# A change to a kernel

A Trainium2 kernel in Tile. Each change is traced through the code before it is run; then its result is given, and at the end why.

## The inputs

From the reference program:

~~~python
D_MODEL = 1024
BATCH = 1
SEQ = 512
DEPTH = 4
N_MIXERS = 3
D_FF = 4 * D_MODEL
Q_BLOCK = 128
ROPE_BASE = 10000.0
EPS = 1e-6
NEG_INF = -1e30
MLA_HEADS = 8
MLA_Q_RANK = 256
MLA_KV_RANK = 128
MLA_NOPE = 128
MLA_ROPE = 64
MLA_V = 128
SB_HEADS = 16
SB_HEAD_DIM = D_MODEL // SB_HEADS
RET_HEADS = 4
RET_KEY_DIM = D_MODEL // RET_HEADS
RET_VAL_DIM = 2 * D_MODEL // RET_HEADS
RET_CHUNK = 128
N_MLA_LAYERS = (DEPTH + 2) // 3
N_SB_LAYERS = (DEPTH + 1) // 3
N_RET_LAYERS = DEPTH // 3
DEPTH_2 = 1
HEAD_DIM = 64
ROPE_DIMS = HEAD_DIM // 4
ROPE_THETA = 500000.0
NORM_EPS = 1e-6
NEG_INF_2 = -1e30
NSA_HEADS = 8
NSA_KV_GROUPS = 2
NSA_Q_PER_KV = NSA_HEADS // NSA_KV_GROUPS
CMP_BLOCK = 32
CMP_STRIDE = 16
CMP_HIDDEN = 256
SLC_BLOCK = 64
SLC_TOPN = 16
FORCE_SCORE = 1e3
WIN = 512
NSA_QBLOCK = 64
DIL_PATTERNS = ((128, 1), (512, 4), (2048, 16))
DIL_GROUPS = len(DIL_PATTERNS)
DIL_HEADS_PER_GROUP = 4
DIL_WIDTH = DIL_HEADS_PER_GROUP * HEAD_DIM
DIL_BLOCK = 128
def setup_inputs(seed=0):
    out = dict(first_inputs(seed))
    for name, value in second_inputs(seed + 1).items():
        if name != "x":
            out[name + "_2"] = value
    return out
def setup_inputs(seed=0):
    import zlib
    import numpy as np
    out = dict(_drawn_inputs(seed))
    spreads = {}
    factors = {'mla_q_norm': 4.087,
     'ret_gn_g': 2.841,
     'norm1_g_2': 5.163,
     'nsa_q_norm_2': 8.0,
     'nsa_k_norm_2': 8.0,
     'cmp_pe_k_2': 8.0,
     'cmp_pe_v_2': 7.553,
     'dil_q_norm_2': 8.0,
     'dil_k_norm_2': 8.0,
     'norm2_g_2': 13.544}
    for name, (base, spread) in spreads.items():
        noise = np.random.default_rng([zlib.crc32(name.encode()), seed]).standard_normal(out[name].shape)
        drawn = base * np.exp(spread * noise) if base else spread * noise
        out[name] = __import__('jax').numpy.asarray(drawn.astype(out[name].dtype))
    for name, factor in factors.items():
        out[name] = (out[name] * factor).astype(out[name].dtype)
    return out
~~~

## The kernel

This version passes the check below. Parts that the changes do not touch are left out, as marked.

~~~python
import math
import numpy as np
import concourse.bass as bass
import concourse.tile as tile
from concourse import mybir
F32 = mybir.dt.float32
F32R = mybir.dt.float32r
BF = mybir.dt.bfloat16
I32 = mybir.dt.int32
U32 = mybir.dt.uint32
AF = mybir.ActivationFunctionType
OP = mybir.AluOpType
AX = mybir.AxisListType
PSUM = bass.MemoryType.PSUM
# ... lines 15 to 25 left out
def weave(*lists):
    items = []
    for li, l in enumerate(lists):
        for k, f in enumerate(l):
            items.append(((k + 0.5) / len(l), li, k, f))
    for it in sorted(items, key=lambda z: z[:3]):
        it[3]()
def along(*lists):
    items = []
    for li, l in enumerate(lists):
        total, at = sum(z[1] for z in l), 0.0
        for k, (f, n) in enumerate(l):
            items.append(((at + 0.5 * n) / total, li, k, f))
            at += n
    return [it[3] for it in sorted(items, key=lambda z: z[:3])]
class Net:
# ... lines 42 to 48 stand in the diff
        mm(out, l[0], r[1], start=False, stop=False)
        mm(out, l[1], r[0], start=False, stop=stop)
    def split(self, hi, lo, src, hi_eng="act", lo_eng="dve"):
        nc = self.nc
        if hi_eng == "act":
            nc.scalar.activation(hi, src, AF.Copy)
        else:
            nc.vector.tensor_copy(hi, src)
        if lo_eng == "dve":
            nc.vector.tensor_sub(lo, src, f32(hi))
        else:
            nc.gpsimd.tensor_sub(lo, src, f32(hi))
    def stage(self):
        self.sn += 1
        if self.wide and self.sn % 10 in (1, 4, 6, 9):
            return self.g.tile([128, 1024], F32, tag="mod", bufs=4, name="ug")
        if self.wide and self.sn % 10 in (2, 5, 8):
            return self.g.tile([128, 1024], F32, tag="y", bufs=4, name="uy")
        return self.g.tile([128, 1024], F32, tag="wst", bufs=3, name="wst")
    def wload(self, src, k, n, lo_eng="pool", x=None):
        nc = self.nc
        st = self.stage()
        nc.sync.dma_start(st[:, : k * n], src)
        if x is None:
            self.wn += 1
            x = self.wn % (3 + self.wxn) >= 3
        pool, bufs = (self.wx, self.wxn) if x and self.wxn else (self.g, 3)
        hi = pool.tile([128, 1024], F32R, tag="whi", bufs=bufs, name="whi")
        lo = pool.tile([128, 1024], F32R, tag="wlo", bufs=bufs, name="wlo")
        self.split(hi[:, : k * n], lo[:, : k * n], st[:, : k * n], "act", lo_eng)
        v = lambda t: t[:, : k * n].rearrange("p (k n) -> p k n", k=k)
        return v(hi), v(lo)
# ... lines 81 to 90 left out
        for _ in range(3):
# ... lines 92 to 98 left out
    def small(self, shape, tag, bufs=4, dt=F32):
        return self.g.tile(shape, dt, tag=tag, bufs=bufs, name=tag)
    def sumsq(self, src, acc, n=1024):
        j = self.g.tile([128, 512], BF, tag="junk", bufs=1, name="junk")
        self.nc.scalar.activation(j[:, :n], src, AF.Square, accum_out=acc)
    def ps(self):
        return self.pp.tile([128, 512], F32, tag="ps", bufs=2, name="ps")
    def tp(self):
        return self.pp.tile([128, 512], F32, tag="tp", bufs=2, name="tp")
    def row_bank(self):
        self.rn += 1
        return self.ps() if self.rn % 2 else self.tp()
    def acc(self):
        return self.pp.tile([128, 512], F32, tag="acc", bufs=4, name="acc")
    def transpose_into(self, src_blocks, hi, lo, bank=None):
        nc = self.nc
        p = self.acc() if bank is None else bank
        n = len(src_blocks)
        for j, s in enumerate(src_blocks):
            nc.tensor.transpose(p[:, j * 128 : (j + 1) * 128], s, self.ident)
        pv = p[:, : n * 128]
        if len(hi.shape) == 3:
            pv = pv.rearrange("p (n c) -> p n c", n=n)
        self.split(hi, lo, pv)
    def setup(self):
        nc, g, a = self.nc, self.g, self.a
        ident = g.tile([128, 128], F32, tag="ident", bufs=1, name="ident")
        nc.sync.dma_start(ident, a["ident"])
        self.ident = ident
# ... lines 128 to 131 left out
        m = g.tile([128, 1024], F32, tag="hnat", bufs=2, name="mtmp")[:, :256].rearrange("p (m c) -> p m c", m=2)
# ... lines 133 to 135 left out
        c = g.tile([128, 1024], F32, tag="hnat", bufs=2, name="c")[:, :8]
# ... lines 137 to 147 left out
    def rope_tables(self, col, signed):
        nc = self.nc
        cs = self.g.tile([128, 1024], F32, tag="mod", bufs=4, name="cs")
        cos, sin = cs[:, :512], cs[:, 512:]
        ia = self.g.tile([128, 1024], F32, tag="hnat", bufs=2, name="ia")
        kr = self.g.tile([128, 1024], F32, tag="hnat", bufs=2, name="kr")
# ... lines 154 to 158 left out
        for t, off, add in ((cos, 0.25, math.pi / 2), (sin, 0.0, 0.0)):
# ... lines 160 to 172 left out
        acc = g.tile([128, 1024], F32, tag="adacc", bufs=1, name="adacc")
        for k in range(8):
            st = g.tile([128, 1024], F32, tag="wst", bufs=3, name="wst")
# ... lines 176 to 180 left out
        b = g.tile([128, 1024], F32, tag="hnat", bufs=2, name="adb")
        nc.sync.dma_start(b, a["ada_b"][i, m : m + 1, :].to_broadcast([128, 1024]))
        out = g.tile([128, 1024], F32, tag="mod", bufs=4, name="mod")
        gi = {1: 0, 2: 1, 4: 2, 5: 3}.get(m)
        if gi is not None:
            ng = g.tile([128, 1024], F32, tag="ng", bufs=1, name="ng")
# ... lines 187 to 197 left out
    def new_hT(self):
        hi = self.g.tile([128, 8, 512], F32R, tag="hThi", bufs=1, name="hThi")
        lo = self.g.tile([128, 8, 512], F32R, tag="hTlo", bufs=1, name="hTlo")
        return hi, lo
    def pre_norm(self, t, A, B, hT, h=None, eng=("pool", "dve", "dve")):
# ... lines 203 to 206 left out
            h = self.g.tile([128, 1024], F32, tag="hnat", bufs=2, name="hnat")
# ... lines 208 to 212 left out
        sl = slice(t * 128, t * 128 + 128)
# ... lines 214 to 227 left out
    def mm_nat(self, lhs, unit, nk, evac, tail=8, lo_eng="pool", unit_k=2):
        nu = nk // unit_k
        nt = min(tail // unit_k, nu)
        for half in range(2):
# ... lines 232 to 250 left out
        with self.tc.tile_pool(name="ffn%d" % i, bufs=1) as p:
# ... lines 252 to 285 left out
                def lhs(k, t):
                    gh, gl = gs[c * FT + k]
                    sl = slice(t * 128, t * 128 + 128)
                    return gh[:, sl], gl[:, sl]
# ... lines 290 to 313 left out
        uv = self.g.tile([128, 1024], F32, tag="hnat", bufs=2, name="uv")
# ... lines 315 to 319 left out
    def pair(self, pool, tag, bufs, shape=(128, 512)):
        return (pool.tile(list(shape), F32R, tag=tag + "h", bufs=bufs, name=tag + "h"),
                pool.tile(list(shape), F32R, tag=tag + "l", bufs=bufs, name=tag + "l"))
    def mla(self, j, hT, done, mid):
        nc, a, tc = self.nc, self.a, self.tc
        scale = 192.0 ** -0.5
        with tc.tile_pool(name="mla%d" % j, bufs=1) as p:
            self.wx, self.wxn = p, 2
            cos, sin = self.rope_tables(0, True)
            gn = self.g.tile([128, 1024], F32, tag="ng", bufs=1, name="gn")
# ... lines 330 to 343 left out
                ln = self.g.tile([128, 1024], F32, tag="hnat", bufs=2, name="ln")
# ... lines 345 to 369 left out
            W, Q, KK, PE_, PR, PS = {}, {}, {}, {}, {}, {}
# ... lines 371 to 400 left out
            def rows(h):
                rs = slice(h % 2 * 64, h % 2 * 64 + 64)
                PS[h] = [None] * 4
                def row(t):
                    n = 128 * (t + 1)
                    m = max(n, 256)
                    sl = slice(t * 128, n)
                    qq, kk, qpe = Q[h], KK[h], PE_[h // 2]
                    ps = self.row_bank()
                    self.mm3(ps[:, :m], (qq[0][:, sl], qq[1][:, sl]), (kk[0][:, :m], kk[1][:, :m]), True, False)
                    self.mm3(ps[:, :m], (qpe[0][rs, sl], qpe[1][rs, sl]), (kpe[0][rs, :m], kpe[1][rs, :m]), False, False)
                    nc.tensor.matmul(ps[:, sl], self.identb, self.masks[:, 0], start=False, stop=True)
                    PS[h][t] = self.softmax_row(p, ps, t, scale)
                return [lambda t=t: row(t) for t in range(4)]
            def out(h):
                c0 = (h % 4) * 128
                v = V[h // 4]
                return self.attend(p, PS[h], lambda jj: (v[jj][:, 0, c0 : c0 + 128], v[jj][:, 1, c0 : c0 + 128]), oT[0][:, h], oT[1][:, h])
# ... lines 419 to 437 left out
            def lhs(k, t):
                sl = slice(t * 128, t * 128 + 128)
                return oT[0][:, k, sl], oT[1][:, k, sl]
            self.mm_nat(lhs, lambda half, u: a["mla_out"][j, half, u], 8, done)
            self.wx, self.wxn = None, 0
    def sb(self, j, hT, done, mid):
        nc, a, tc, g = self.nc, self.a, self.tc, self.g
        scale = 64.0 ** -0.5
        with tc.tile_pool(name="sb", bufs=1) as po:
            oTf = po.tile([128, 8, 512], F32, tag="oTf", bufs=1, name="oTf")
            with tc.tile_pool(name="sbi", bufs=1) as p:
# ... lines 449 to 451 left out
                V, QK, PS = {}, {}, {}
# ... lines 453 to 497 left out
                def out(h):
                    c0 = (h // 2 % 2) * 128
                    rs = slice(h % 2 * 64, h % 2 * 64 + 64)
                    v = V[h // 4]
                    return self.attend(p, PS[h], lambda jj: (v[jj // 2][:, jj % 2, 0, c0 : c0 + 128], v[jj // 2][:, jj % 2, 1, c0 : c0 + 128]),
                                       oTf[rs, h // 2], None, rs)
# ... lines 504 to 520 left out
        oT = [self.new_hT()]
# ... lines 522 to 526 left out
        def lhs(k, t):
            sl = slice(t * 128, t * 128 + 128)
            d = oT[k // 8]
            return d[0][:, k % 8, sl], d[1][:, k % 8, sl]
        self.mm_nat(lhs, unit, nk, done)
    def ret(self, j, hT, done, mid):
        nc, a, tc, g = self.nc, self.a, self.tc, self.g
        with tc.tile_pool(name="ret", bufs=1) as po:
            oTf = po.tile([128, 16, 512], F32, tag="oTf", bufs=1, name="oTf")
            cos, sin = self.rope_tables(1, False)
            with tc.tile_pool(name="reti", bufs=1) as p:
                GD, QK, V, SD, SG = {}, {}, {}, {}, {}
                def consts(h):
                    gd = g.tile([128, 1024], F32, tag="ng", bufs=1, name="gd")
# ... lines 541 to 552 left out
                        u = g.tile([128, 1024], F32, tag="hnat", bufs=2, name="u")
                        v = g.tile([128, 1024], F32, tag="hnat", bufs=2, name="v")
# ... lines 555 to 578 left out
                    def use(t, ps):
                        vt = g.tile([128, 2, 512], F32R, tag="y", bufs=4, name="v")
                        self.split(vt[:, 0], vt[:, 1], ps)
                        V[h][t] = vt
                    tokens(a["ret_vg"][j, 0, h], use)
                def gates(h):
                    SG[h] = [None] * 4
                    def use(t, ps):
                        s_ = p.tile([128, 512], F32, tag="sg", bufs=4, name="sg")
                        nc.scalar.activation(s_, ps, AF.Silu)
                        nc.gpsimd.tensor_mul(s_, s_, GD[h][0])
                        SG[h][t] = s_
# ... lines 591 to 601 left out
                        sf = g.tile([128, 1024], F32, tag="hnat", bufs=2, name="sf")
# ... lines 603 to 606 left out
                def out(h):
                    def tok(t):
                        ps = self.row_bank()
                        sd, v, sg = SD[h], V[h], SG[h][t]
# ... lines 611 to 617 left out
                    def tr(t):
                        sg = SG[h][t]
                        pt = self.acc()
# ... lines 621 to 635 left out
            with tc.tile_pool(name="reto", bufs=1) as p2:
                self.out_proj(oTf, 16, lambda half, u: a["ret_out"][j, half, u], done, p2)
    def softmax_row(self, p, ps, t, scale, gate=None):
# ... lines 639 to 647 left out
        nc.scalar.activation(e, ps, AF.Exp, bias=sm[:, 1:2], scale=scale, accum_out=sm[:, 2:3])
# ... lines 649 to 653 left out
    def attend(self, p, P, V, ohi, olo, rows=slice(0, 128), po=None, first=True, last=True):
        nc = self.nc
        st = {"po": po}
        pts = [None] * 4
        def tr(jj):
            n = 512 - 128 * jj
            if jj == 3:
                pt = self.pair(p, "pz", 1, (128, 256))
# ... lines 662 to 664 left out
            else:
                pt = self.pair(p, "pt", 2)
                pt = d = [z[:, :n] for z in pt]
            self.transpose_into([P[t][:, jj * 128 : (jj + 1) * 128] for t in range(jj, 4)], d[0], d[1])
            pts[jj] = pt
        def pv(jj):
            if st["po"] is None:
                st["po"] = [self.acc()]
            o = st["po"][0]
            self.mm3(o[:, min(jj, 2) * 128 :], V(jj), pts[jj], first and jj == 0, last and jj == 3)
        def fin():
            if last:
                o = st["po"][0][rows]
                if olo is None:
                    nc.scalar.activation(ohi, o, AF.Copy)
                else:
                    self.split(ohi, olo, o)
        return [lambda: tr(0), lambda: tr(1), lambda: (pv(0), tr(2)), lambda: (pv(1), tr(3)), lambda: pv(2), lambda: (pv(3), fin())]
    def bcast(self, src, n, tag="mod", bufs=4):
# ... lines 684 to 695 stand in the diff
            nc.vector.memset(ss, 64.0)
        nc.vector.reduce_sum(ss[:np_, :nh], V3(sq), axis=AX.X)
        r = self.rstd([ss[:, :nh]], nh, 64)[:np_]
# ... lines 699 to 712 stand in the diff
            w = self.wload(units[u], ku, n)
            for kk in range(ku):
                k = u * ku + kk
# ... lines 716 to 790 stand in the diff
                rm = p.tile([128, 1], F32, tag="rm", bufs=1, name="rm")
                nc.sync.dma_start(rm, a["rowmask"])
                gq = self.bcast(a["q_gain"], 512)
# ... lines 794 to 811 stand in the diff
                    self.split(vt[:, 0], vt[:, 1], ps)
                    V.append(vt)
                gates = p.tile([128, 4, 24], F32, tag="gates", bufs=1, name="gates")
                for t, ps in enumerate(self.natural(lhs, a["nsa_g"], 8, 24)):
                    nc.scalar.activation(gates[:, t], ps[:, :24], AF.Sigmoid)
                gc = gates[:, 0].rearrange("p (h b) -> p h b", b=3)[:, :, 0]
                nc.vector.tensor_scalar(gc, gc, rm[:, 0:1], None, op0=OP.mult)
                PS, PO = {}, {}
                def small(h):
                    pr, g_ = h // 2, h // 4
                    rs = slice(h % 2 * 64, h % 2 * 64 + 64)
                    Pc = []
                    def row(t):
                        ps = self.row_bank()
                        sl = slice(t * 128, t * 128 + 128)
                        self.mm3(ps[:, :32], (qT[0][rs, pr, sl], qT[1][rs, pr, sl]), (kc[0][rs, g_], kc[1][rs, g_]), True, False)
                        nc.tensor.matmul(ps[:, :32], self.identb, cmb[:, t], start=False, stop=True)
                        e = p.tile([128, 32], F32, tag="Pc", bufs=8, name="Pc")
                        self.gated_row(e, ps[:, :32], scale, gates[:, t, 3 * h : 3 * h + 1])
                        Pc.append(e)
                    def use():
                        pt = self.acc()
                        for t in range(4):
                            nc.tensor.transpose(pt[:32, t * 128 : t * 128 + 128], Pc[t], self.ident)
                        pct = tuple(z[:32] for z in self.pair(p, "pt", 2))
                        self.split(pct[0], pct[1], pt[:32])
                        PO[h] = [self.acc()]
                        self.mm3(PO[h][0], (vc[0][:, g_], vc[1][:, g_]), pct, True, False)
                    return [lambda t=t: row(t) for t in range(4)], use
                def rows(h, br):
                    pr, kx = h // 2, 2 * br + h // 4
                    rs = slice(h % 2 * 64, h % 2 * 64 + 64)
                    PS[h, br] = [None] * 4
                    def row(t):
                        n = 128 * (t + 1)
                        m = max(n, 256)
                        sl = slice(t * 128, n)
                        ps = self.row_bank()
                        self.mm3(ps[:, :m], (qT[0][rs, pr, sl], qT[1][rs, pr, sl]), (kT[0][rs, kx, :m], kT[1][rs, kx, :m]), True, False)
                        nc.tensor.matmul(ps[:, sl], self.identb, self.masks[:, 0], start=False, stop=True)
                        PS[h, br][t] = self.softmax_row(p, ps, t, scale, gates[:, t, 3 * h + 1 + br : 3 * h + 2 + br])
                    return [lambda t=t: row(t) for t in range(4)]
                def out(h, br):
                    c0 = (2 * br + h // 4) * 128
                    rs = slice(h % 2 * 64, h % 2 * 64 + 64)
                    return self.attend(p, PS[h, br], lambda jj: (V[jj][:, 0, c0 : c0 + 128], V[jj][:, 1, c0 : c0 + 128]),
                                       oT[rs, h // 2], None, rs, PO[h], False, br == 1)
                uses = {}
                for s in range(17):
                    L = []
                    if s >= 1:
                        h, br = divmod(s - 1, 2)
                        if br == 0:
                            uses[h]()
                        L.append(out(h, br))
                    if s < 16:
                        h, br = divmod(s, 2)
                        L.append(rows(h, br))
# ... lines 870 to 877 stand in the diff
        with tc.tile_pool(name="dil", bufs=1) as p:
            rp = p.tile([128, 4, 32], F32, tag="rp", bufs=1, name="rp")
            nc.sync.dma_start(rp, a["rope2"][5:9].rearrange("t p c -> p t c"))
            mk = p.tile([128, 8, 128], BF, tag="mk", bufs=1, name="mk")
            m = self.g.tile([128, 1024], F32, tag="hnat", bufs=2, name="m")
# ... lines 883 to 902 stand in the diff
                PS = {}
                def rows(hh):
                    rs = slice(hh * 64, hh * 64 + 64)
                    PS[hh] = [None] * 4
                    def row(b):
                        sl = slice(b * 128, b * 128 + 128)
                        q = lambda x: (qT[0][rs, x, sl], qT[1][rs, x, sl])
                        ps = self.row_bank()
                        self.mm3(ps, q(0), (kT[0][rs, 0], kT[1][rs, 0]), True, False)
                        for c in range(4):
                            nc.tensor.matmul(ps[:, c * 128 : c * 128 + 128], self.identb, mk[:, b - c + 3], start=False, stop=c == 3)
                        p2 = self.row_bank()
                        for x in (1, 2):
                            o2 = p2[:, x * 128 - 128 : x * 128]
                            self.mm3(o2, q(x), (kT[0][rs, x, sl], kT[1][rs, x, sl]), True, False)
                            nc.tensor.matmul(o2, self.identb, self.masks[:, 0] if x == 1 else mk[:, 7], start=False, stop=True)
                        sm = p.tile([128, 8], F32, tag="smd", bufs=4, name="smd")
                        nc.vector.reduce_max(sm[:, 0:1], ps, axis=AX.X)
                        nc.vector.reduce_max(sm[:, 1:2], p2[:, :256], axis=AX.X)
# ... lines 922 to 926 left out
                        nc.vector.tensor_add(sm[:, 6:7], sm[:, 4:5], sm[:, 5:6])
                        nc.vector.reciprocal(sm[:, 7:8], sm[:, 6:7])
                        nc.gpsimd.tensor_scalar(e0, e0, sm[:, 7:8], None, op0=OP.mult)
# ... lines 930 to 936 stand in the diff
                        if c == 0:
                            st["po"] = self.acc()
                        pt = self.pair(p, "pt", 2)
                        self.transpose_into([PS[hh][b][0][:, c * 128 : c * 128 + 128] for b in range(4)], pt[0], pt[1])
                        st["pt", c] = pt
                    def near2(c):
                        self.mm3(st["po"], (V[c][:, 0, 0:128], V[c][:, 1, 0:128]), st["pt", c], c == 0, False)
                    def far(x):
                        pt = self.pair(p, "pt", 2)
                        self.transpose_into([PS[hh][b][1][:, x * 128 - 128 : x * 128] for b in range(4)], pt[0], pt[1])
                        st["pt", x + 3] = pt
                    def far2(x):
                        pt = st["pt", x + 3]
                        for b in range(4):
                            sl = slice(b * 128, b * 128 + 128)
                            self.mm3(st["po"][:, sl], (V[b][:, 0, x * 128 : x * 128 + 128], V[b][:, 1, x * 128 : x * 128 + 128]), (pt[0][:, sl], pt[1][:, sl]), False, x == 2 and b == 3)
                        if x == 2:
# ... lines 954 to 1007 stand in the diff
                    sl = slice(half * 512, half * 512 + 512)
                    nc.vector.tensor_add(self.x[t][:, sl], ps, self.x[t][:, sl])
                    if half == 1:
                        if t == 0:
                            st["hT"] = self.new_hT()
# ... lines 1013 to 1016 left out
                mlhs = lambda k, t: (mT[0][:, k, t * 128 : t * 128 + 128], mT[1][:, k, t * 128 : t * 128 + 128])
                self.mm_nat(mlhs, lambda half, u: a["w_o"][half, u], 8, done)
        return st["h"], st["hT"]
    def peer(self, hn, hT):
        nc, a, tc, g = self.nc, self.a, self.tc, self.g
        X, NT, N = 64, 128, 384
        self.wide = True
        with tc.tile_pool(name="peer", bufs=1) as p, tc.tile_pool(name="peerd", bufs=1, space=bass.MemoryType.DRAM) as pd:
# ... lines 1025 to 1038 left out
            Q = {}
# ... lines 1040 to 1044 left out
                q = g.tile([128, 2, 512], F32R, tag="hnat", bufs=2, name="q")
# ... lines 1046 to 1061 left out
            def decode(t):
                B4 = [128, 4, 16, 16]
                sc, ci = sc4[:, t], ci4[:, t]
# ... lines 1065 to 1084 left out
                def look(c, f):
                    hs = slice(4 * f, 4 * f + 4)
                    eq = g.tile(B4, F32, tag="ng" if f else "adacc", bufs=1, name="eq")
# ... lines 1088 to 1090 left out
                def fin():
                    fl = lambda z: z.rearrange("p h k -> p (h k)")
# ... lines 1093 to 1108 left out
            SG = {}
# ... lines 1110 to 1115 left out
                oh = g.tile([128, 2, 4, 128], F32, tag="hnat", bufs=2, name="oh")
# ... lines 1117 to 1133 left out
            HS, W = {}, {}
# ... lines 1135 to 1174 left out
            at = p.tile([128, 128], F32, tag="at", bufs=1, name="at")
# ... lines 1176 to 1219 left out
            for k, i in enumerate(seq):
                step = []
# ... lines 1222 to 1246 left out
    def run(self):
        nc, tc, a = self.nc, self.tc, self.a
        with tc.tile_pool(name="g", bufs=1) as g, tc.tile_pool(name="pp", bufs=1, space=PSUM) as pp:
# ... lines 1250 to 1307 left out
def _units(w, ku, nb):
    K, N = w.shape
    return np.ascontiguousarray(
        w.reshape(K // (128 * ku), ku, 128, N // nb, nb).transpose(3, 0, 2, 1, 4)
    ).reshape(N // nb, K // (128 * ku), 128, ku * nb)
def _halves_swapped(w, d):
    K, N = w.shape
    return w.reshape(K, N // d, 2, d // 2)[:, :, ::-1].reshape(K, N)
def second_layout(n, o):
    w = n["w_in_2"]
    row = lambda v: np.ascontiguousarray(v).reshape(1, -1)
    o["norm1_g"], o["norm2_g"] = row(n["norm1_g_2"]), row(n["norm2_g_2"])
    cuts = np.cumsum([0, 512] + [128] * 6 + [24, 2304, 2048])
# ... lines 1321 to 1327 stand in the diff
    o["q_gain"] = row(np.tile(n["nsa_q_norm_2"], 8))
    kn = n["nsa_k_norm_2"]
    o["k_gain"] = row(np.concatenate([kn[1], kn[1], kn[2], kn[2]]))
    o["kc_gain"] = row(np.tile(kn[0], 2))
    pe, w1, w2 = [], [], []
    for z in "kv":
        e = n["cmp_pe_%s_2" % z]
        pe.append(np.concatenate([e[:16].T, e[16:].T], axis=0))
        v = n["cmp_w1_%s_2" % z].reshape(2, 4, 4, 64, 256)
        w1.append(v.transpose(1, 0, 3, 2, 4).reshape(4, 128, 1024))
# ... lines 1338 to 1348 stand in the diff
    o["peer_u"], o["peer_v"] = n["peer_u_2"], n["peer_v_2"]
    o["peer_uT"] = n["peer_u_2"].reshape(128, 128, 8, 128).transpose(0, 3, 2, 1).reshape(128, 128, 1024)
    inv = np.float32(500000.0) ** (-(np.arange(8, dtype=np.float32) * np.float32(2.0) / np.float32(16)))
    def tab(pos):
        ang = (pos.astype(np.float32)[:, None] * inv[None, :].astype(np.float32)).astype(np.float64)
        c, s = np.cos(ang), np.sin(ang)
        return np.concatenate([c, c, -s, s], axis=1).astype(np.float32)
    p = np.arange(128)
    cmp_pos = np.minimum(16 * p + 31, 16 * 31 + 31)
    o["rope2"] = np.stack([tab(128 * t + p) for t in range(4)] + [tab(cmp_pos)] + [tab(4 * p + b) for b in range(4)])
    nn = np.arange(32)
    tok = np.arange(512).reshape(4, 128, 1)
    o["cmask"] = np.where((16 * nn + 31 <= tok) & (nn < 31), 0, NEG).astype(np.float32)
    o["rowmask"] = (p >= 31).astype(np.float32).reshape(128, 1)
# ... lines 1363 to 1367 left out
def layout(inp):
# ... lines 1369 to 1384 left out
        pe.append(np.stack([_units(np.concatenate([z, z], 1), 8, 128)[0, 0] for z in (kp, ks)]))
# ... lines 1386 to 1394 left out
    kv = n["mla_w_kv_up"].reshape(2, 128, 8, 2, 128)
# ... lines 1396 to 1430 left out
~~~

## The check

Each version is built for the chip and then run in the instruction-level simulator with its race detector on. The run must end, and the outputs must be finite and agree with the reference within bounds. A version can fail by a data race, a semaphore race, a deadlock, NaN or inf, wrong values, a read of memory that it has not written, or a refusal by the build. The simulator fills memory that was never written with NaN and refuses most reads of bytes that still belong to an earlier tile. Tile gives a tile its slot at its first write; tiles of one tag take their slots in the order in which the code first writes them, while other ready work may be reordered; a deadlock over slots is found when the kernel is built.

## Change 1, to the kernel above

~~~diff
--- before.py
+++ after.py
@@ -42,7 +42,7 @@
     def __init__(self, tc, a, out, upto=99):
         self.tc, self.nc, self.a, self.out, self.upto = tc, tc.nc, a, out, upto
         self.wx, self.wxn, self.wn, self.rn = None, 0, 0, 0
-        self.wide, self.sn = False, 0
+        self.wide, self.sn, self.nn = False, 0, 0
     def mm3(self, out, l, r, start, stop):
         mm = self.nc.tensor.matmul
         mm(out, l[0], r[0], start=start, stop=False)
@@ -684,12 +684,17 @@
         t = self.g.tile([128, 1024], F32, tag=tag, bufs=bufs, name="bc")
         self.nc.sync.dma_start(t[:, :n], src.to_broadcast([128, n]))
         return t[:, :n]
+    def scratch(self):
+        self.nn += 1
+        if self.nn % 2:
+            self.sc = self.g.tile([128, 2, 512], F32, tag="hnat", bufs=2, name="nr")
+        return self.sc[:, 1 - self.nn % 2]
     def norm_rope(self, ps, n, gain, cs, np_=128):
         nc = self.nc
         nh = n // 64
         V3 = lambda t: t.rearrange("p (h d) -> p h d", d=64)
-        w = self.g.tile([128, 1024], F32, tag="hnat", bufs=2, name="nr")
-        sq, nat = w[:np_, 512 : 512 + n], w[:np_, :n]
+        w = self.scratch()
+        sq, nat = w[:np_, 256 : 256 + n], w[:np_, :n]
         nc.scalar.activation(sq, ps, AF.Square)
         ss = self.small([128, 8], "sm", 6)
         if np_ < 128:
@@ -699,14 +704,30 @@
         nc.vector.tensor_tensor(V3(nat), V3(ps), r[:, :, None].to_broadcast([np_, nh, 64]), op=OP.mult)
         nc.gpsimd.tensor_mul(nat, nat, gain)
         v = V3(nat)[:, :, 0:16]
-        A = w[:np_, 512 : 512 + nh * 16].rearrange("p (h d) -> p h d", d=16)
-        B = w[:np_, 640 : 640 + nh * 16].rearrange("p (h d) -> p h d", d=16)
+        A = w[:np_, 256 : 256 + nh * 16].rearrange("p (h d) -> p h d", d=16)
+        B = w[:np_, 384 : 384 + nh * 16].rearrange("p (h d) -> p h d", d=16)
         bc = lambda s, d: s[:, None, :].to_broadcast([np_, nh, d])
         nc.vector.tensor_tensor(A, v, bc(cs[:, 0:16], 16), op=OP.mult)
         nc.vector.tensor_tensor(B[:, :, 0:8], v[:, :, 8:16], bc(cs[:, 16:24], 8), op=OP.mult)
         nc.vector.tensor_tensor(B[:, :, 8:16], v[:, :, 0:8], bc(cs[:, 24:32], 8), op=OP.mult)
         nc.vector.tensor_tensor(v, A, B, op=OP.add)
         return nat
+    def by_token(self, lhs, jobs):
+        steps, later = [], []
+        def step(units, use, t, st):
+            if t == 0:
+                st["w"] = [self.wload(units[u], 4, 256, ("pool", "dve")[u]) for u in range(2)]
+            ps = self.acc()
+            for k in range(8):
+                w = st["w"][k // 4]
+                self.mm3(ps[:, :256], lhs(k, t), (w[0][:, k % 4], w[1][:, k % 4]), k == 0, k == 7)
+            later.append(use(t, ps[:, :256]))
+            if len(later) > 2:
+                later.pop(0)()
+        for units, use in jobs:
+            st = {}
+            steps += [lambda units=units, use=use, t=t, st=st: step(units, use, t, st) for t in range(4)]
+        return steps + [lambda: later.pop(0)(), lambda: later.pop(0)()]
     def natural(self, lhs, units, ku, n):
         pv = [self.acc() for _ in range(4)]
         for u in range(8 // ku):
@@ -716,75 +737,84 @@
                 for t in range(4):
                     self.mm3(pv[t][:, :n], lhs(k, t), (w[0][:, kk], w[1][:, kk]), k == 0, k == 7)
         return pv
-    def compress(self, p, pout, z, hT, cs):
-        nc, a = self.nc, self.a
-        pe = p.tile([128, 16], F32, tag="pe", bufs=1, name="pe")
-        nc.sync.dma_start(pe, a["cmp_pe"][z])
-        X = p.tile([128, 16, 2, 31], F32, tag="X", bufs=1, name="X")
-        for g_ in range(2):
+    def compress(self, pout, z, hT, cs, res):
+        nc, a, g = self.nc, self.a, self.g
+        st = {}
+        fl = lambda t: t.rearrange("p b n -> p (b n)")
+        def grouped(g_):
+            if g_ == 0:
+                st["c"] = c = g.tile([128, 1024], F32, tag=("adacc", "ng")[z], bufs=1, name="c")
+                nc.sync.dma_start(c[:, :16], a["cmp_pe"][z])
+                st["X"] = g.tile([128, 1024], F32, tag="mod", bufs=4, name="X")[:, :992].rearrange("p (q g n) -> p q g n", q=16, g=2)
             w = self.wload(a["z_cmp"][z, g_], 8, 128)
-            ps = self.acc()
+            ps = self.ps()
             for k in range(8):
                 self.mm3(ps, (w[0][:, k], w[1][:, k]), (hT[0][:, k], hT[1][:, k]), k == 0, k == 7)
             v = ps.rearrange("p (n q) -> p q n", q=16)
             for hf in range(2):
                 r = slice(hf * 64, hf * 64 + 64)
-                nc.vector.tensor_tensor(X[r, :, g_, :], v[r, :, hf : hf + 31], pe[r, :, None].to_broadcast([64, 16, 31]), op=OP.add)
-        Xs = self.pair(p, "Xs", 1, (128, 16, 62))
-        self.split(Xs[0].rearrange("p q n -> p (q n)"), Xs[1].rearrange("p q n -> p (q n)"), X.rearrange("p q g n -> p (q g n)"))
-        ph = self.ps()
-        for u in range(4):
+                nc.vector.tensor_tensor(st["X"][r, :, g_, :], v[r, :, hf : hf + 31], st["c"][r, :16, None].to_broadcast([64, 16, 31]), op=OP.add)
+            if g_ == 1:
+                Xs = [g.tile([128, 1024], F32R, tag="y", bufs=4, name="Xs")[:, :992] for _ in range(2)]
+                self.split(Xs[0], Xs[1], st["X"].rearrange("p q g n -> p (q g n)"))
+                st["Xs"] = [x.rearrange("p (q n) -> p q n", q=16) for x in Xs]
+        def hidden(u):
+            if u == 0:
+                st["ph"] = self.ps()
+            Xs, ph = st["Xs"], st["ph"]
             w = self.wload(a["cmp_w1"][z, u], 4, 256)
             for kk in range(4):
                 q = 4 * u + kk
                 self.mm3(ph[:62, :256], (Xs[0][:, q], Xs[1][:, q]), (w[0][:, kk], w[1][:, kk]), q == 0, q == 15)
-        hid = p.tile([62, 256], F32, tag="hid", bufs=1, name="hid")
-        nc.scalar.activation(hid, ph[:62, :256], AF.Gelu_apprx_tanh)
-        pt = self.ps()
-        for b in range(2):
-            nc.tensor.transpose(pt[:, b * 62 : b * 62 + 62], hid[:, b * 128 : b * 128 + 128], self.ident[:62, :62])
-        hs = self.pair(p, "hs", 1, (128, 2, 62))
-        fl = lambda t: t.rearrange("p b n -> p (b n)")
-        self.split(fl(hs[0]), fl(hs[1]), pt[:, :124])
-        w2 = self.wload(a["cmp_w2"][z], 2, 64)
-        po = self.ps()
-        for g_ in range(2):
+            if u == 3:
+                st["hid"] = hid = st["c"][:62, 256:512]
+                nc.scalar.activation(hid, ph[:62, :256], AF.Gelu_apprx_tanh)
+        def turn():
+            pt = self.ps()
             for b in range(2):
-                s = slice(g_ * 31, g_ * 31 + 31)
-                self.mm3(po[:31, g_ * 64 : g_ * 64 + 64], (hs[0][:, b, s], hs[1][:, b, s]), (w2[0][:, b], w2[1][:, b]), b == 0, b == 1)
-        if z == 1:
-            out = self.pair(pout, "vc", 1, (32, 2, 128))
-            zs = p.tile([32, 2, 2, 64], F32, tag="zs", bufs=1, name="zs")
-            nc.vector.memset(zs, 0.0)
+                nc.tensor.transpose(pt[:, b * 62 : b * 62 + 62], st["hid"][:, b * 128 : b * 128 + 128], self.ident[:62, :62])
+            st["hs"] = hs = self.pair(pout, "hs", 1, (128, 2, 62))
+            self.split(fl(hs[0]), fl(hs[1]), pt[:, :124])
+        def second():
+            hs = st["hs"]
+            w2 = self.wload(a["cmp_w2"][z], 2, 64)
+            po = self.ps()
+            for g_ in range(2):
+                for b in range(2):
+                    s = slice(g_ * 31, g_ * 31 + 31)
+                    self.mm3(po[:31, g_ * 64 : g_ * 64 + 64], (hs[0][:, b, s], hs[1][:, b, s]), (w2[0][:, b], w2[1][:, b]), b == 0, b == 1)
+            dup = st["c"][:32, 512:768].rearrange("p (g d e) -> p g d e", g=2, d=2)
+            nc.vector.memset(dup, 0.0)
+            if z == 1:
+                for d in range(2):
+                    nc.scalar.activation(dup[:31, :, d], po[:31, :128].rearrange("p (g d) -> p g d", g=2), AF.Copy)
+                res[1] = out = self.pair(pout, "vc", 1, (32, 2, 128))
+                self.split(out[0], out[1], dup.rearrange("p g d e -> p g (d e)"))
+                return
+            gain = st["c"][:31, 768:896]
+            nc.sync.dma_start(gain, a["kc_gain"].to_broadcast([31, 128]))
+            nat = self.norm_rope(po[:31, :128], 128, gain, cs, 31)
             for d in range(2):
-                nc.scalar.activation(zs[:31, :, d], po[:31, :128].rearrange("p (g d) -> p g d", g=2), AF.Copy)
-            self.split(out[0], out[1], zs.rearrange("p g d e -> p g (d e)"))
-            return out
-        gain = p.tile([31, 128], F32, tag="kcg", bufs=1, name="kcg")
-        nc.sync.dma_start(gain, a["kc_gain"].to_broadcast([31, 128]))
-        nat = self.norm_rope(po[:31, :128], 128, gain, cs, 31)
-        dup = p.tile([32, 2, 2, 64], F32, tag="dupc", bufs=1, name="dupc")
-        nc.vector.memset(dup, 0.0)
-        for d in range(2):
-            nc.vector.tensor_copy(dup[:31, :, d], nat.rearrange("p (g d) -> p g d", g=2))
-        out = self.pair(pout, "kc", 1, (128, 2, 32))
-        pt = self.ps()
-        for g_ in range(2):
-            nc.tensor.transpose(pt[:, g_ * 32 : g_ * 32 + 32], dup[:, g_].rearrange("p d e -> p (d e)"), self.ident[:32, :32])
-        self.split(fl(out[0]), fl(out[1]), pt[:, :64])
-        return out
-    def nsa(self, hT, oT):
+                nc.vector.tensor_copy(dup[:31, :, d], nat.rearrange("p (g d) -> p g d", g=2))
+            st["dup"] = dup
+        def last():
+            if z == 1:
+                return
+            res[0] = out = self.pair(pout, "kc", 1, (128, 2, 32))
+            pt = self.ps()
+            for g_ in range(2):
+                nc.tensor.transpose(pt[:, g_ * 32 : g_ * 32 + 32], st["dup"][:, g_].rearrange("p d e -> p (d e)"), self.ident[:32, :32])
+            self.split(fl(out[0]), fl(out[1]), pt[:, :64])
+        return [lambda: grouped(0), lambda: grouped(1)], [lambda u=u: hidden(u) for u in range(4)] + [turn, second, last]
+    def nsa(self, hT, oT, fill):
         nc, a, tc, g = self.nc, self.a, self.tc, self.g
         scale = 0.125
         lhs = lambda k, t: (hT[0][:, k, t * 128 : t * 128 + 128], hT[1][:, k, t * 128 : t * 128 + 128])
         with tc.tile_pool(name="nsk", bufs=1) as pk:
             rp = pk.tile([128, 5, 32], F32, tag="rp", bufs=1, name="rp")
             nc.sync.dma_start(rp, a["rope2"][0:5].rearrange("t p c -> p t c"))
-            with tc.tile_pool(name="cmp", bufs=1) as pc:
-                kc = self.compress(pc, pk, 0, hT, rp[:31, 4])
-                vc = self.compress(pc, pk, 1, hT, None)
             with tc.tile_pool(name="nsa", bufs=1) as p:
-                cm = p.tile([128, 4, 32], F32, tag="cmf", bufs=1, name="cmf")
+                cm = self.scratch()[:, :128].rearrange("p (t c) -> p t c", t=4)
                 nc.sync.dma_start(cm, a["cmask"].rearrange("t p c -> p t c"))
                 cmb = p.tile([128, 4, 32], BF, tag="cmb", bufs=1, name="cmb")
                 nc.vector.tensor_copy(cmb, cm)
@@ -794,18 +824,31 @@
                 gk = self.bcast(a["k_gain"], 256)
                 qT = self.pair(p, "qT", 1, (128, 4, 512))
                 kT = self.pair(p, "kT", 1, (128, 4, 512))
-                for t, ps in enumerate(self.natural(lhs, a["nsa_q"], 2, 512)):
-                    nat = self.norm_rope(ps, 512, gq, rp[:, t])
-                    sl = slice(t * 128, t * 128 + 128)
-                    self.transpose_into([nat[:, b * 128 : b * 128 + 128] for b in range(4)], qT[0][:, :, sl], qT[1][:, :, sl])
-                for t, ps in enumerate(self.natural(lhs, a["nsa_k"], 4, 256)):
-                    nat = self.norm_rope(ps[:, :256], 256, gk, rp[:, t])
-                    dup = g.tile([128, 1024], F32, tag="hnat", bufs=2, name="dup")
+                def use_q(pp):
+                    def use(t, ps):
+                        nat = self.norm_rope(ps, 256, gq[:, pp * 256 : pp * 256 + 256], rp[:, t])
+                        sl = slice(t * 128, t * 128 + 128)
+                        bl = slice(2 * pp, 2 * pp + 2)
+                        return lambda: self.transpose_into([nat[:, b * 128 : b * 128 + 128] for b in range(2)], qT[0][:, bl, sl], qT[1][:, bl, sl], self.tp())
+                    return use
+                def use_k(t, ps):
+                    nat = self.norm_rope(ps, 256, gk, rp[:, t])
+                    dup = g.tile([128, 1024], F32, tag="mod", bufs=4, name="dup")
                     dv = dup[:, :512].rearrange("p (x d e) -> p x d e", x=4, d=2)
                     for d in range(2):
                         nc.gpsimd.tensor_copy(dv[:, :, d], nat.rearrange("p (x e) -> p x e", x=4))
                     sl = slice(t * 128, t * 128 + 128)
-                    self.transpose_into([dup[:, b * 128 : b * 128 + 128] for b in range(4)], kT[0][:, :, sl], kT[1][:, :, sl])
+                    return lambda: self.transpose_into([dup[:, b * 128 : b * 128 + 128] for b in range(4)], kT[0][:, :, sl], kT[1][:, :, sl], self.tp())
+                kv = {}
+                c0, c1 = (self.compress(pk, z, hT, rp[:31, 4], kv) for z in range(2))
+                st = self.by_token(lhs, [(a["nsa_q"][0], use_q(0)), (a["nsa_q"][1], use_q(1)), (a["nsa_k"], use_k)])
+                for f in st[:4]:
+                    f()
+                weave(st[4:], c0[0] + c1[0] + c0[1])
+                kc = kv[0]
+                for f in c1[1]:
+                    f()
+                vc = kv[1]
                 V = []
                 for ps in self.natural(lhs, a["nsa_v"], 2, 512):
                     vt = g.tile([128, 2, 512], F32R, tag="y", bufs=4, name="v")
@@ -870,8 +913,10 @@
                         if br == 0:
                             r, uses[h] = small(h)
                             L.append(r)
+                    if s % 2 == 0 and fill:
+                        L.append([fill.pop(0)])
                     weave(*L)
-    def dil(self, hT, oT):
+    def dil(self, hT, oT, fill):
         nc, a, tc, g = self.nc, self.a, self.tc, self.g
         scale = 0.125
         lhs = lambda k, b: (hT[0][:, k, b : 512 : 4], hT[1][:, k, b : 512 : 4])
@@ -883,20 +928,22 @@
             mv = m.rearrange("p (x c) -> p x c", x=8)
             nc.sync.dma_start(mv, a["dmask"].rearrange("x p c -> p x c"))
             nc.vector.tensor_copy(mk, mv)
-            gq = self.bcast(a["dq_gain"], 384)
-            gk = self.bcast(a["dk_gain"], 384)
+            gn = self.bcast(a["dqk_gain"], 768)
+            tail = []
             for pr in range(2):
-                T = []
-                for s, gain in ((0, gq), (1, gk)):
-                    d = self.pair(p, "t%d" % s, 1, (128, 3, 512))
-                    for b, ps in enumerate(self.natural(lhs, a["dil_qkv"][pr, s], 2, 384)):
-                        nat = self.norm_rope(ps[:, :384], 384, gain, rp[:, b])
+                T = self.pair(p, "t", 1, (128, 6, 512))
+                qT, kT = [z[:, 0:3] for z in T], [z[:, 3:6] for z in T]
+                def use_qk(x):
+                    def use(b, ps):
+                        nat = self.norm_rope(ps, 256, gn[:, x * 256 : x * 256 + 256], rp[:, b])
                         sl = slice(b * 128, b * 128 + 128)
-                        self.transpose_into([nat[:, x * 128 : x * 128 + 128] for x in range(3)], d[0][:, :, sl], d[1][:, :, sl])
-                    T.append(d)
-                qT, kT = T
+                        bl = slice(2 * x, 2 * x + 2)
+                        return lambda: self.transpose_into([nat[:, y * 128 : y * 128 + 128] for y in range(2)], T[0][:, bl, sl], T[1][:, bl, sl], self.tp())
+                    return use
+                steps = self.by_token(lhs, [(a["dil_qk"][pr, x], use_qk(x)) for x in range(3)])
+                weave(steps, *tail)
                 V = []
-                for ps in self.natural(lhs, a["dil_qkv"][pr, 2], 2, 384):
+                for ps in self.natural(lhs, a["dil_v"][pr], 2, 384):
                     vt = g.tile([128, 2, 512], F32R, tag="y", bufs=4, name="v")
                     self.split(vt[:, 0, :384], vt[:, 1, :384], ps[:, :384])
                     V.append(vt)
@@ -930,7 +977,7 @@
                         nc.gpsimd.tensor_scalar(e1, e1, sm[:, 7:8], None, op0=OP.mult)
                         PS[hh][b] = (e0, e1)
                     return [lambda b=b: row(b) for b in range(4)]
-                def out(hh):
+                def out(hh, pr=pr, V=V, PS=PS):
                     rs = slice(hh * 64, hh * 64 + 64)
                     st = {}
                     def near(c):
@@ -954,54 +1001,52 @@
                             nc.scalar.activation(oT[rs, pr].rearrange("p (i b) -> p b i", b=4), st["po"][rs].rearrange("p (b i) -> p b i", b=4), AF.Copy)
                     return [lambda: near(0), lambda: near(1), lambda: (near2(0), near(2)), lambda: (near2(1), near(3)), lambda: (near2(2), far(1)),
                             lambda: (near2(3), far(2)), lambda: far2(1), lambda: far2(2)]
-                weave(rows(0))
+                fl = [fill.pop(0) for _ in range(min(2, len(fill)))]
+                weave(rows(0), fl)
                 weave(out(0), rows(1))
-                weave(out(1))
+                tail = [out(1)]
+            weave(*tail, fill)
     def block2(self, hT):
         nc, a, tc, g = self.nc, self.a, self.tc, self.g
         lhs = lambda k, t: (hT[0][:, k, t * 128 : t * 128 + 128], hT[1][:, k, t * 128 : t * 128 + 128])
-        with tc.tile_pool(name="b2", bufs=1) as pb:
+        with tc.tile_pool(name="b2", bufs=1) as pb, tc.tile_pool(name="b2d", bufs=1, space=bass.MemoryType.DRAM) as pd:
+            Md = pd.tile([16, 128, 512], F32, tag="Md", bufs=1, name="Md")
             oTf = pb.tile([128, 6, 512], F32, tag="oTf", bufs=1, name="oTf")
-            self.nsa(hT, oTf[:, 0:4])
-            self.dil(hT, oTf[:, 4:6])
+            def gate(j):
+                w = self.wload(a["merge_g"][j], 8, 128)
+                ps = self.row_bank()
+                for k in range(8):
+                    self.mm3(ps, (w[0][:, k], w[1][:, k]), (hT[0][:, k], hT[1][:, k]), k == 0, k == 7)
+                s_ = pb.tile([128, 512], F32, tag="mgs", bufs=1, name="mgs")
+                nc.scalar.activation(s_, ps, AF.Copy)
+                nc.sync.dma_start(Md[j], s_)
+            fill = [lambda j=j: gate(j) for j in range(16)]
+            self.nsa(hT, oTf[:, 0:4], fill)
+            self.dil(hT, oTf[:, 4:6], fill)
             if self.upto == 9:
                 for t in range(4):
                     for k in range(6):
                         nc.sync.dma_start(self.out[t, :, k * 128 : k * 128 + 128], oTf[:, k, t * 128 : t * 128 + 128])
                 return
             with tc.tile_pool(name="mg", bufs=1) as p:
-                mf = [p.tile([128, 1024], F32, tag="mf%d" % t, bufs=1, name="mf") for t in range(4)]
                 oT = self.pair(p, "oS", 1, (128, 6, 512))
                 for k in range(6):
                     self.split(oT[0][:, k], oT[1][:, k], oTf[:, k])
-                for half in range(2):
-                    hs = slice(half * 512, half * 512 + 512)
+                mT = self.new_hT()
+                for j in range(8):
+                    w = self.wload(a["up"][j], 6, 128)
+                    m = []
                     for br, k0, nk in ((0, 0, 4), (1, 4, 2)):
-                        sg = []
-                        for ps in self.natural(lhs, a["merge_g"][br, half], 2, 512):
-                            s_ = p.tile([128, 512], F32, tag="sg", bufs=4, name="sg")
-                            nc.scalar.activation(s_, ps, AF.Sigmoid)
-                            sg.append(s_)
-                        pv = [self.acc() for _ in range(4)]
-                        for u in range(nk // 2):
-                            w = self.wload(a["up"][half, k0 // 2 + u], 2, 512)
-                            for kk in range(2):
-                                k = k0 + 2 * u + kk
-                                for t in range(4):
-                                    sl = slice(t * 128, t * 128 + 128)
-                                    self.mm3(pv[t], (oT[0][:, k, sl], oT[1][:, k, sl]), (w[0][:, kk], w[1][:, kk]), k == k0, k == k0 + nk - 1)
-                        for t in range(4):
-                            if br == 0:
-                                nc.vector.tensor_mul(mf[t][:, hs], pv[t], sg[t])
-                            else:
-                                nc.vector.tensor_mul(sg[t], pv[t], sg[t])
-                                nc.gpsimd.tensor_add(mf[t][:, hs], mf[t][:, hs], sg[t])
-                mT = self.new_hT()
-                for t in range(4):
-                    sl = slice(t * 128, t * 128 + 128)
-                    for q in range(2):
-                        self.transpose_into([mf[t][:, (4 * q + j) * 128 : (4 * q + j + 1) * 128] for j in range(4)],
-                                            mT[0][:, 4 * q : 4 * q + 4, sl], mT[1][:, 4 * q : 4 * q + 4, sl])
+                        sg = p.tile([128, 512], F32, tag="sg", bufs=4, name="sg")
+                        nc.sync.dma_start(sg, Md[br * 8 + j])
+                        nc.scalar.activation(sg, sg, AF.Sigmoid)
+                        ps = self.acc()
+                        for k in range(k0, k0 + nk):
+                            self.mm3(ps, (w[0][:, k], w[1][:, k]), (oT[0][:, k], oT[1][:, k]), k == k0, k == k0 + nk - 1)
+                        nc.vector.tensor_mul(sg, ps, sg)
+                        m.append(sg)
+                    nc.gpsimd.tensor_add(m[0], m[0], m[1])
+                    self.split(mT[0][:, j], mT[1][:, j], m[0])
                 st = {}
                 g2 = self.bcast(a["norm2_g"], 1024)
                 def done(t, half, ps):
@@ -1321,7 +1366,7 @@
     q, kc, vc, ks, vs, kw, vw, gt, dl, mg = (w[:, cuts[i] : cuts[i + 1]] for i in range(10))
     dup = lambda z: np.concatenate([z, z], axis=1)
     o["z_cmp"] = np.stack([np.stack([_units(dup(z[:, g * 64 : g * 64 + 64]), 8, 128)[0, 0] for g in range(2)]) for z in (kc, vc)])
-    o["nsa_q"] = _units(q, 2, 512)[0]
+    o["nsa_q"] = _units(q, 4, 256)
     o["nsa_k"] = _units(np.concatenate([ks, kw], 1), 4, 256)[0]
     o["nsa_v"] = _units(np.concatenate([dup(z[:, g * 64 : g * 64 + 64]) for z in (vs, vw) for g in range(2)], 1), 2, 512)[0]
     o["nsa_g"] = _units(gt, 8, 24)[0]
@@ -1338,11 +1383,12 @@
         w2.append(_units(n["cmp_w2_%s_2" % z], 2, 64)[0, 0])
     o["cmp_pe"], o["cmp_w1"], o["cmp_w2"] = np.stack(pe), np.stack(w1), np.stack(w2)
     d = dl.reshape(1024, 3, 3, 2, 128).transpose(3, 2, 0, 1, 4)
-    o["dil_qkv"] = np.stack([np.stack([_units(d[pr, s].reshape(1024, 384), 2, 384)[0] for s in range(3)]) for pr in range(2)])
-    o["dq_gain"] = row(np.repeat(n["dil_q_norm_2"], 2, axis=0))
-    o["dk_gain"] = row(np.repeat(n["dil_k_norm_2"], 2, axis=0))
-    o["merge_g"] = _units(mg, 2, 512).reshape(2, 2, 4, 128, 1024)
-    o["up"] = _units(np.concatenate([n["w_up_nsa_2"], n["w_up_dil_2"]], 0), 2, 512)
+    d = d.reshape(2, 3, 1024, 384)
+    o["dil_qk"] = np.stack([_units(np.concatenate([d[pr, 0], d[pr, 1]], axis=1), 4, 256) for pr in range(2)])
+    o["dil_v"] = np.stack([_units(d[pr, 2], 2, 384)[0] for pr in range(2)])
+    o["dqk_gain"] = row(np.concatenate([np.repeat(n["dil_%s_norm_2" % z], 2, axis=0) for z in "qk"]))
+    o["merge_g"] = _units(mg, 8, 128)[:, 0]
+    o["up"] = _units(np.concatenate([n["w_up_nsa_2"], n["w_up_dil_2"]], 0), 6, 128)[:, 0]
     o["w_o"] = _units(n["w_o_2"], 2, 512)
     o["peer_wq"] = _units(n["peer_wq_2"], 8, 128)[:, 0]
     o["subkeys"] = n["peer_subkeys_2"].transpose(0, 2, 1)
~~~

### Trace

1. Hunks in order.
 - `__init__` gains `self.nn`.
 - `scratch` hands out halves of a `[128, 2, 512]` tile on tag `hnat` (2 slots), and `norm_rope` is squeezed into 512 columns.
 - `by_token` is new: `acc` banks, two `wload`s per job, deferred transposes.
 - `compress` is cut into steps, with its tiles moved to `adacc`/`ng`, `mod`, `y` and `ps`.
 - `nsa` weaves q, k and compression, and `dup` moves to `mod`.
 - `dil` has one T pair of 6 blocks and a deferred `tail`.
 - `block2` has 16 `gate` fillers into the DRAM tile `Md`, and a transposed merge.
 - The layouts of `nsa_q`, `dil_qk`, `dil_v`, `dqk_gain`, `merge_g` and `up` change.

2. Does `norm_rope` overlap itself in 512 columns? The callers give n = 256 (q, k, dil) or 128 (kc). `nat` is 0:256 and `sq` is 256:512. With nh = 4, A is 256:320 and B is 384:448. A and B overwrite `sq` only after `reduce_sum` has read it, and nothing meets `nat`. The old n = 512 and 384 callers are gone from the printed lines.

3. Which half comes when? nn = 1 (`cm`) opens a tile and gives index 0; nn = 2 gives index 1 of the same tile; nn = 3 opens the next. In `nsa` there is 1 for `cm`, 12 for `use`, 1 for kc: 14, even. `dil` adds 12 per pair, so each pair starts on a fresh tile.

4. Can the two `hnat` slots deadlock on deferred transposes? Uses 0..11 get nn 2..13, so the tiles are (cm,0), (1,2), (3,4), (5,6) and so on. Use 3 needs (cm,0): transpose 0 was popped after step 2, when `later` held three. Use 5 needs (1,2): transpose 2 was popped after step 4. Use 11 opens (11, kc), needing (7,8); 8 is a k use whose `nat` is already copied to `dup`.

5. Where does kc's call fall? The woven lists have 10 and 11 entries. `second` is entry 9 of 11, at 0.864, after the first trailing pop (0.85) and after all uses (last 0.75). So nn = 14 is the second half of use 11's tile, and no other `hnat` allocation intervenes. In `dil` the tiles are (0,1), (2,3), (4,5): use 4 needs transpose 1, popped after step 3. `m` is consumed by the `mk` copy. The cycle does not arise.

6. The deferred list: 12 appends, with a pop at each of steps 2..11, leave two; the two final lambdas pop them. Job and loop variables are bound as lambda defaults. `T` in `use_qk` is read within its own `pr` trip.

7. Weights: `whi`/`wlo` have 3 slots. A job holds two over four steps, and a woven `wload` uses the third. Before the weave, job 0 is finished at `st[:4]`. Then come B0 at 0.045 and job 1's two at 0.05, which need job 0's slots and get them. Grouped B1 at 0.136 needs B0's. Job 2 at 0.45 needs job 1's, whose last matmuls are at 0.35. Every needed release is traced earlier.

8. PSUM: `ph` spans hidden 0..3 on `ps`, and between them only `acc` and `tp` are taken. `turn`, `second` and `last` each take one `ps`, with releases before. `by_token` uses `acc`; the `dil` tail also takes `acc` (po plus transposes), at most four in sequence, all released by earlier-traced work. Transposes go to `tp`, drained by `split`.

9. Tag `mod` (4): gq, gk, X0, X1, then four `dup`. X0 and X1 end with the Xs splits (positions 0.136 and 0.318); `dup` starts at 0.45. gq ends at 0.35. Three slots remain beside gk, and at most three `dup` are pending. Tag `y` (4): two Xs per z, exactly four; V follows z = 1's `hidden`. In `dil`, pair 1's V comes after `weave(steps, *tail)`, which holds the last readers of pair 0's V.

10. Does the shared tile `c` alias? Columns 0:16 pe, 256:512 hid, 512:768 dup, 768:896 gain are disjoint. `dup` is memset over 32 rows before rows 0..30 are filled, so the transpose with `ident[:32, :32]` reads written bytes. z = 0 uses `adacc` and z = 1 `ng`; no printed allocation of either tag lies between. X's 992 columns equal 16·2·31, all written: two groups, two partition halves, 31 columns.

11. Fill count: s = 0, 2, …, 16 pops nine; `dil` pops two per pair, leaving three for `weave(*tail, fill)`. That makes 16, so every `Md[j]` is written before the merge reads `Md[br * 8 + j]`. `Md` is a Tile tile, so its DMA write-to-read edge gets a semaphore; the Trainium skill's DMA page says only completion orders these, and that wait is what Tile emits. `mgs` with one slot is reused after its store.

12. Layouts. `_units(mg, 8, 128)[:, 0]` is [16,128,1024], with j = br·8 + feature block. `up` has K = 768 = 128·6 and gives [8,128,768]; w block k matches oT block k (0..3 nsa, 4..5 dil). The output is [feature, token], exactly mT's layout, so the transposes go. Raw logits are stored and the sigmoid is applied on load. `nsa_q` is [2,2,128,1024], so pp picks heads 4pp..4pp+3 and blocks 2pp, 2pp+1.

13. Dil: columns q|k total 768, so job x covers blocks 2x and 2x+1 of T. qT is 0:3 and kT 3:6. The gain row is 384 + 384 in the same order. Job 1 straddles q and k, and its gain slice 256:512 straddles alike. T's one slot for pair 1 needs rows(1) of pair 0, already traced. `out` binds `pr`, `V` and `PS` as defaults, so the late tail uses the old pair.

14. `mT = self.new_hT()` reuses hT's single slot; hT's last readers are the gates, traced before. The local `lhs` is no longer called.

15. Operands: `tensor_mul(sg, ps, sg)` has one PSUM input on VectorE. GpSimd touches only SBUF in `tensor_add(m[0], m[0], m[1])` and the `dup` copies. In-place sigmoid on SBUF is legal.

16. Space: `mgs` adds 2 KiB through `block2`, and `hs` about 1 KiB in `nsk`. `cmf` (512 bytes) goes, as do the `cmp` pool and 16 KiB of `mf`. T is the old two pairs' 48 KiB. The whole total cannot be formed from the printed lines, a small open risk.

17. Weighing: no fault was met. The riskiest new access is the half-tile `scratch` under deferred transposes; `if len(later) > 2: later.pop(0)()` with the even count of calls closes it. The residual risk is SBUF room or an unseen line using a shared tag. The forecast is a pass.

Verdict before the run: it passes the check (chance of passing: 78 in 100).

### Result

The version passed the check.

## Why change 1 passed

A near version deadlocked:

~~~text
DeadlockException: Deadlock detected!
Tile pzh_24055 (needed by I-24057, InstMemset from kernel.py::663) is waiting for a slot of tag 'pzh' (without tag= or offset=, a tile's tag is its name) of pool 'nsa' (bufs=1); all of that tag's slots are held by pzh_23905.
Tile pzl_24056 (needed by I-24058, InstMemset from kernel.py::663) is waiting for a slot of tag 'pzl' (without tag= or offset=, a tile's tag is its name) of pool 'nsa' (bufs=1); all of that tag's slots are held by pzl_23906.
Tile nr_22936 (needed by I-22937, InstActivation from kernel.py::697) is waiting for a slot of tag 'adacc' of pool 'g' (bufs=1); all of that tag's slots are held by c_22594.
[cut]
~~~

From that version to this one:

~~~diff
--- before.py
+++ after.py
@@ -687,6 +687,7 @@
     def scratch(self):
         self.nn += 1
-        tag = ("hnat", "adacc", "hnat", "ng")[self.nn % 4]
-        return self.g.tile([128, 1024], F32, tag=tag, bufs=2 if tag == "hnat" else 1, name="nr")
+        if self.nn % 2:
+            self.sc = self.g.tile([128, 2, 512], F32, tag="hnat", bufs=2, name="nr")
+        return self.sc[:, 1 - self.nn % 2]
     def norm_rope(self, ps, n, gain, cs, np_=128):
         nc = self.nc
@@ -694,5 +695,5 @@
         V3 = lambda t: t.rearrange("p (h d) -> p h d", d=64)
         w = self.scratch()
-        sq, nat = w[:np_, 512 : 512 + n], w[:np_, :n]
+        sq, nat = w[:np_, 256 : 256 + n], w[:np_, :n]
         nc.scalar.activation(sq, ps, AF.Square)
         ss = self.small([128, 8], "sm", 6)
@@ -704,6 +705,6 @@
         nc.gpsimd.tensor_mul(nat, nat, gain)
         v = V3(nat)[:, :, 0:16]
-        A = w[:np_, 512 : 512 + nh * 16].rearrange("p (h d) -> p h d", d=16)
-        B = w[:np_, 640 : 640 + nh * 16].rearrange("p (h d) -> p h d", d=16)
+        A = w[:np_, 256 : 256 + nh * 16].rearrange("p (h d) -> p h d", d=16)
+        B = w[:np_, 384 : 384 + nh * 16].rearrange("p (h d) -> p h d", d=16)
         bc = lambda s, d: s[:, None, :].to_broadcast([np_, nh, d])
         nc.vector.tensor_tensor(A, v, bc(cs[:, 0:16], 16), op=OP.mult)
~~~

The easiest place to break is the scratch tile of `norm_rope`, because its calls run while the compression tile `c` is live. `grouped(0)` gives `c` the only slot of `adacc` or `ng`, and `second` and `last` still use its `dup` columns.

In the near version the tag came from `("hnat", "adacc", "hnat", "ng")[self.nn % 4]`. With `cm` as call 1, q/k uses 0 to 11 are calls 2 to 13. Call 9 (use 7, at 0.35 of the weave) asks for `adacc` after `c` took it at 0.045, while `second` and `last` come at 0.864 and 0.955. The kc call inside `second` takes its `sm` tile after use 7's, and tiles of one tag are first written in code order. So `c` likely cannot be released.

The message says it: `nr_22936` waits for `adacc`, held by `c_22594`. Which call that is, is not named; the `pzh` and `pzl` waits are likely downstream. The rules come from the check's text and the message.

Here `scratch` draws only on `hnat`, one tile for two calls, so it never asks for `c`'s tags. Deferred transposes, or copies such as those to `dup`, still release each `hnat` tile before its slot is needed again.

On a chip. No chip run of this version is shown, and a pass in the simulator leaves that open.

The trace in hindsight. Steps 4 and 5 decided it, with step 10's "no printed allocation of either tag lies between", which closes the conflict that stopped the near version. Step 17 credits the deferred pops and not this tag separation.

Step 8, "at most four in sequence", is false: one tail takes `po` plus six transpose banks, seven `acc` tiles, woven with twelve from `by_token`.

Step 16, "the old two pairs' 48 KiB", is false: 6·512·4 bytes is 12 KiB, times two tiles 24 KiB, as the two old pairs also held.

The pass settles the open doubt on SBUF room and on unseen users of the shared tags, which steps 10, 16 and 17 left to unprinted lines.

To carry over. When scratch tiles and a long-lived tile are put on shared single-slot tags in woven code, check that the long-lived tile's last read does not depend, through data or the order of first writes in a tag, on a scratch request on that tag that comes after the long-lived tile's first write.
